# Thinning the semaphore waits of the mixture-of-experts group loop on the Scalar and Tensor engines

A Trainium2 kernel in raw Bass, reviewed for correctness before it was run.

## The reference

~~~python
import jax
import jax.numpy as jnp
from jax import lax
import numpy as np
D_MODEL = 1024
BATCH = 1
SEQ = 256
DEPTH = 2
HEAD_DIM = 64
ROPE_THETA = 10000.0
NORM_EPS = 1e-6
MOBA_HEADS = 8
MOBA_BLOCK = 256
MOBA_TOPK = 3
MOBA_Q_CHUNK = 128
MOBA_WIDTH = MOBA_HEADS * HEAD_DIM
RET_HEADS = 4
RET_QK_DIM = 64
RET_V_DIM = 128
RET_CHUNK = 128
RET_THETA = 10000.0
RET_QK_WIDTH = RET_HEADS * RET_QK_DIM
RET_V_WIDTH = RET_HEADS * RET_V_DIM
EVEN_IN_WIDTH = 3 * MOBA_WIDTH + 2 * RET_QK_WIDTH + 2 * RET_V_WIDTH
EVEN_MIX_WIDTH = MOBA_WIDTH + RET_V_WIDTH
DIL_HEADS = D_MODEL // HEAD_DIM
DIL_PATTERNS = ((128, 1), (512, 4), (2048, 16))
DIL_BLOCK = 128
ODD_IN_WIDTH = 3 * DIL_HEADS * HEAD_DIM
ODD_MIX_WIDTH = DIL_HEADS * HEAD_DIM
MOE_GROUPS = 4
MOE_EXPERTS_PER_GROUP = 8
MOE_EXPERTS = MOE_GROUPS * MOE_EXPERTS_PER_GROUP
MOE_TOPK = 2
MOE_HIDDEN = D_MODEL // 2
MOE_ROW_BLOCK = 128
kernel_name = 'hybrid_moba_retnet_dilated_hmoe'
def rms_norm(x, gain):
    xf = x.astype(jnp.float32)
    y = xf * lax.rsqrt(jnp.mean(xf * xf, axis=-1, keepdims=True) + NORM_EPS)
    return (y * gain.astype(jnp.float32)).astype(x.dtype)
def split_heads(t, n_heads):
    b, s, _ = t.shape
    return t.reshape(b, s, n_heads, -1).transpose(0, 2, 1, 3)
def merge_heads(t):
    b, h, s, d = t.shape
    return t.transpose(0, 2, 1, 3).reshape(b, s, h * d)
def rotary(x):
    s, dh = x.shape[2], x.shape[3]
    half = dh // 2
    inv_freq = 1.0 / (ROPE_THETA ** (jnp.arange(half, dtype=jnp.float32) * (2.0 / dh)))
    ang = jnp.arange(s, dtype=jnp.float32)[:, None] * inv_freq[None, :]
    cos, sin = jnp.cos(ang), jnp.sin(ang)
    xf = x.astype(jnp.float32)
    x1, x2 = xf[..., :half], xf[..., half:]
    return jnp.concatenate([x1 * cos - x2 * sin, x1 * sin + x2 * cos], axis=-1).astype(x.dtype)
def retnet_rotation(x):
    s, dk = x.shape[2], x.shape[3]
    half = dk // 2
    freq = 1.0 / (RET_THETA ** jnp.linspace(0.0, 1.0, half, dtype=jnp.float32))
    ang = jnp.arange(s, dtype=jnp.float32)[:, None] * freq[None, :]
    cos, sin = jnp.cos(ang), jnp.sin(ang)
    xf = x.astype(jnp.float32).reshape(x.shape[:-1] + (half, 2))
    xe, xo = xf[..., 0], xf[..., 1]
    out = jnp.stack([xe * cos - xo * sin, xe * sin + xo * cos], axis=-1)
    return out.reshape(x.shape).astype(x.dtype)
def moba_attention(q, k, v):
    b, h, s, dh = q.shape
    n_blk = -(-s // MOBA_BLOCK)
    sp = n_blk * MOBA_BLOCK
    pad = ((0, 0), (0, 0), (0, sp - s), (0, 0))
    q, k, v = jnp.pad(q, pad), jnp.pad(k, pad), jnp.pad(v, pad)
    scale = dh ** -0.5
    k_blocks = k.reshape(b, h, n_blk, MOBA_BLOCK, dh)
    v_blocks = v.reshape(b, h, n_blk, MOBA_BLOCK, dh)
    k_mean = k_blocks.astype(jnp.float32).mean(axis=3).astype(q.dtype)
    gate = jnp.einsum('bhsd,bhnd->bhsn', q, k_mean).astype(jnp.float32)
    q_blk = jnp.arange(sp) // MOBA_BLOCK
    fully_past = jnp.arange(n_blk)[None, :] < q_blk[:, None]
    gate = jnp.where(fully_past, gate, -jnp.inf)
    n_sel = min(MOBA_TOPK, n_blk)
    _, sel = lax.top_k(gate, n_sel)
    sel_ok = sel < q_blk[:, None]
    bi = jnp.arange(b)[:, None, None, None]
    hi = jnp.arange(h)[None, :, None, None]
    n_chunk = sp // MOBA_Q_CHUNK
    def chunk(c):
        q0 = c * MOBA_Q_CHUNK
        blk = q0 // MOBA_BLOCK
        qc = lax.dynamic_slice_in_dim(q, q0, MOBA_Q_CHUNK, axis=2)
        k_own = lax.dynamic_slice_in_dim(k, blk * MOBA_BLOCK, MOBA_BLOCK, axis=2)
        v_own = lax.dynamic_slice_in_dim(v, blk * MOBA_BLOCK, MOBA_BLOCK, axis=2)
        sel_c = lax.dynamic_slice_in_dim(sel, q0, MOBA_Q_CHUNK, axis=2)
        ok_c = lax.dynamic_slice_in_dim(sel_ok, q0, MOBA_Q_CHUNK, axis=2)
        k_sel = k_blocks[bi, hi, sel_c]
        v_sel = v_blocks[bi, hi, sel_c]
        qpos = q0 + jnp.arange(MOBA_Q_CHUNK)
        kpos = blk * MOBA_BLOCK + jnp.arange(MOBA_BLOCK)
        s_own = jnp.einsum('bhqd,bhkd->bhqk', qc, k_own).astype(jnp.float32) * scale
        s_own = jnp.where(kpos[None, :] <= qpos[:, None], s_own, -jnp.inf)
        s_sel = jnp.einsum('bhqd,bhqnkd->bhqnk', qc, k_sel).astype(jnp.float32) * scale
        s_sel = jnp.where(ok_c[..., None], s_sel, -jnp.inf)
        s_all = jnp.concatenate([s_own, s_sel.reshape(b, h, MOBA_Q_CHUNK, n_sel * MOBA_BLOCK)], axis=-1)
        p = jax.nn.softmax(s_all, axis=-1).astype(v.dtype)
        p_own = p[..., :MOBA_BLOCK]
        p_sel = p[..., MOBA_BLOCK:].reshape(b, h, MOBA_Q_CHUNK, n_sel, MOBA_BLOCK)
        return (jnp.einsum('bhqk,bhkd->bhqd', p_own, v_own)
                + jnp.einsum('bhqnk,bhqnkd->bhqd', p_sel, v_sel))
    out = lax.map(chunk, jnp.arange(n_chunk))
    return out.transpose(1, 2, 0, 3, 4).reshape(b, h, sp, dh)[:, :, :s]
def retention(q, k, v):
    b, h, s, dk = q.shape
    dv = v.shape[-1]
    c = RET_CHUNK
    n = s // c
    log_gamma = jnp.log(1.0 - 2.0 ** (-5.0 - jnp.arange(h, dtype=jnp.float32)))
    qf = q.astype(jnp.float32).reshape(b, h, n, c, dk)
    kf = k.astype(jnp.float32).reshape(b, h, n, c, dk) * (dk ** -0.5)
    vf = v.astype(jnp.float32).reshape(b, h, n, c, dv)
    pos = jnp.arange(c, dtype=jnp.float32)
    rel = pos[:, None] - pos[None, :]
    decay = jnp.where(rel >= 0, jnp.exp(log_gamma[:, None, None] * jnp.maximum(rel, 0.0)), 0.0)
    scores = jnp.einsum('bhnid,bhnjd->bhnij', qf, kf) * decay[None, :, None]
    intra = jnp.einsum('bhnij,bhnje->bhnie', scores, vf)
    k_tail = kf * jnp.exp(log_gamma[:, None] * (c - 1.0 - pos))[None, :, None, :, None]
    chunk_state = jnp.einsum('bhnjd,bhnje->nbhde', k_tail, vf)
    gamma_c = jnp.exp(log_gamma * c)[None, :, None, None]
    def step(r, u):
        return gamma_c * r + u, r
    _, r_prev = lax.scan(step, jnp.zeros((b, h, dk, dv), jnp.float32), chunk_state)
    q_head = qf * jnp.exp(log_gamma[:, None] * (pos + 1.0))[None, :, None, :, None]
    inter = jnp.einsum('bhnid,nbhde->bhnie', q_head, r_prev)
    y = (intra + inter).reshape(b, h, s, dv)
    mu = jnp.mean(y, axis=-1, keepdims=True)
    var = jnp.mean(jnp.square(y - mu), axis=-1, keepdims=True)
    return ((y - mu) * lax.rsqrt(var + NORM_EPS)).astype(v.dtype)
def dilated_branch(q, k, v, window, dil):
    b, h, s, dh = q.shape
    w_d = window // dil
    blk = DIL_BLOCK
    n_blk = -(-s // (dil * blk))
    length = n_blk * blk
    sp = length * dil
    pad = ((0, 0), (0, 0), (0, sp - s), (0, 0))
    q, k, v = jnp.pad(q, pad), jnp.pad(k, pad), jnp.pad(v, pad)
    def decimate(t):
        return t.reshape(b, h, length, dil, dh).transpose(0, 1, 3, 2, 4).reshape(b, h, dil, n_blk, blk, dh)
    def with_prev(t):
        prev = jnp.concatenate([jnp.zeros_like(t[:, :, :, :1]), t[:, :, :, :-1]], axis=3)
        return jnp.concatenate([prev, t], axis=4)
    qd = decimate(q)
    kc = with_prev(decimate(k))
    vc = with_prev(decimate(v))
    a = jnp.arange(blk)[:, None]
    e = jnp.arange(2 * blk)[None, :]
    dist = blk + a - e
    band = (dist >= 0) & (dist <= w_d)
    not_before_start = (jnp.arange(n_blk)[:, None, None] > 0) | (e >= blk)[None]
    mask = band[None] & not_before_start
    sc = jnp.einsum('bhrnqd,bhrnkd->bhrnqk', qd, kc).astype(jnp.float32) * (dh ** -0.5)
    sc = jnp.where(mask, sc, -jnp.inf)
    m = jnp.max(sc, axis=-1, keepdims=True)
    p = jnp.exp(sc - m)
    den = jnp.sum(p, axis=-1, keepdims=True)
    o = jnp.einsum('bhrnqk,bhrnkd->bhrnqd', (p / den).astype(v.dtype), vc)
    lse = (m + jnp.log(den))[..., 0]
    o = o.reshape(b, h, dil, length, dh).transpose(0, 1, 3, 2, 4).reshape(b, h, sp, dh)[:, :, :s]
    lse = lse.reshape(b, h, dil, length).transpose(0, 1, 3, 2).reshape(b, h, sp)[:, :, :s]
    return o, lse
def dilated_mixture(q, k, v):
    branches = [dilated_branch(q, k, v, w, d) for (w, d) in DIL_PATTERNS]
    lses = jnp.stack([l for (_, l) in branches], axis=0)
    wts = jax.nn.softmax(lses, axis=0)
    out = wts[0][..., None] * branches[0][0].astype(jnp.float32)
    for i in range(1, len(branches)):
        out = out + wts[i][..., None] * branches[i][0].astype(jnp.float32)
    return out.astype(q.dtype)
def even_mixer(h, w_in, w_out):
    proj = h @ w_in
    s1 = MOBA_WIDTH
    s2 = 2 * MOBA_WIDTH
    s3 = 3 * MOBA_WIDTH
    s4 = s3 + RET_QK_WIDTH
    s5 = s4 + RET_QK_WIDTH
    s6 = s5 + RET_V_WIDTH
    aq, ak, av, rq, rk, rv, rg = jnp.split(proj, [s1, s2, s3, s4, s5, s6], axis=-1)
    a_out = moba_attention(rotary(split_heads(aq, MOBA_HEADS)),
                           rotary(split_heads(ak, MOBA_HEADS)),
                           split_heads(av, MOBA_HEADS))
    r_out = retention(retnet_rotation(split_heads(rq, RET_HEADS)),
                      retnet_rotation(split_heads(rk, RET_HEADS)),
                      split_heads(rv, RET_HEADS))
    r_out = merge_heads(r_out) * jax.nn.silu(rg)
    return jnp.concatenate([merge_heads(a_out), r_out], axis=-1) @ w_out
def odd_mixer(h, w_in, w_out):
    q, k, v = jnp.split(h @ w_in, 3, axis=-1)
    o = dilated_mixture(rotary(split_heads(q, DIL_HEADS)),
                        rotary(split_heads(k, DIL_HEADS)),
                        split_heads(v, DIL_HEADS))
    return merge_heads(o) @ w_out
def hier_moe(h, w_group, b_group, w_fine, b_fine, w_gate, w_up, w_down):
    b, s, d = h.shape
    n_tok = b * s
    x2 = h.reshape(n_tok, d)
    g_logits = (x2 @ w_group).astype(jnp.float32) + b_group.astype(jnp.float32)
    g_prob = jax.nn.softmax(g_logits, axis=-1)
    g_val, grp = lax.top_k(g_prob, 1)
    f_logits = ((x2 @ w_fine).astype(jnp.float32) + b_fine.astype(jnp.float32)).reshape(
        n_tok, MOE_GROUPS, MOE_EXPERTS_PER_GROUP)
    f_in_group = jnp.take_along_axis(f_logits, grp[:, :, None], axis=1)[:, 0]
    top_v, top_i = lax.top_k(f_in_group, MOE_TOPK)
    gates = g_val * jax.nn.softmax(top_v, axis=-1)
    expert = grp * MOE_EXPERTS_PER_GROUP + top_i
    n_assign = n_tok * MOE_TOPK
    e_flat = expert.reshape(-1)
    t_flat = jnp.repeat(jnp.arange(n_tok, dtype=jnp.int32), MOE_TOPK)
    g_flat = gates.reshape(-1)
    order = jnp.argsort(e_flat)
    e_s, t_s, g_s = e_flat[order], t_flat[order], g_flat[order]
    counts = jnp.bincount(e_flat, length=MOE_EXPERTS)
    starts = jnp.cumsum(counts) - counts
    padded = ((counts + MOE_ROW_BLOCK - 1) // MOE_ROW_BLOCK) * MOE_ROW_BLOCK
    p_ends = jnp.cumsum(padded)
    p_starts = p_ends - padded
    dest = p_starts[e_s] + (jnp.arange(n_assign) - starts[e_s])
    n_blocks = -(-n_assign // MOE_ROW_BLOCK) + MOE_EXPERTS
    n_rows = n_blocks * MOE_ROW_BLOCK
    row_tok = jnp.zeros((n_rows,), jnp.int32).at[dest].set(t_s)
    row_gate = jnp.zeros((n_rows,), jnp.float32).at[dest].set(g_s)
    blk_start = jnp.arange(n_blocks) * MOE_ROW_BLOCK
    blk_exp = jnp.minimum(jnp.searchsorted(p_ends, blk_start, side='right'), MOE_EXPERTS - 1)
    def expert_block(args):
        tok, e = args
        xb = x2[tok]
        hid = jax.nn.silu(xb @ w_gate[e]) * (xb @ w_up[e])
        return hid @ w_down[e]
    ys = lax.map(expert_block, (row_tok.reshape(n_blocks, MOE_ROW_BLOCK), blk_exp)).reshape(n_rows, d)
    out = jnp.zeros((n_tok, d), jnp.float32).at[row_tok].add(ys.astype(jnp.float32) * row_gate[:, None])
    return out.astype(h.dtype).reshape(b, s, d)
def setup_inputs(seed: int = 0) -> dict:
    key = jax.random.key(seed)
    ks = jax.random.split(key, 17)
    n_even = (DEPTH + 1) // 2
    n_odd = DEPTH // 2
    def dense(k, shape, fan_in):
        return jax.random.normal(k, shape, jnp.float32) * (fan_in ** -0.5)
    def gain(k, shape):
        return 1.0 + 0.02 * jax.random.normal(k, shape, jnp.float32)
    return {
        'x': jax.random.normal(ks[0], (BATCH, SEQ, D_MODEL), jnp.float32),
        'mix_norm_even': gain(ks[1], (n_even, D_MODEL)),
        'w_in_even': dense(ks[2], (n_even, D_MODEL, EVEN_IN_WIDTH), D_MODEL),
        'w_out_even': dense(ks[3], (n_even, EVEN_MIX_WIDTH, D_MODEL), EVEN_MIX_WIDTH),
        'mix_norm_odd': gain(ks[4], (n_odd, D_MODEL)),
        'w_in_odd': dense(ks[5], (n_odd, D_MODEL, ODD_IN_WIDTH), D_MODEL),
        'w_out_odd': dense(ks[6], (n_odd, ODD_MIX_WIDTH, D_MODEL), ODD_MIX_WIDTH),
        'ffn_norm': gain(ks[7], (DEPTH, D_MODEL)),
        'w_router_group': dense(ks[8], (DEPTH, D_MODEL, MOE_GROUPS), D_MODEL),
        'b_router_group': 0.01 * jax.random.normal(ks[9], (DEPTH, MOE_GROUPS), jnp.float32),
        'w_router_expert': dense(ks[10], (DEPTH, D_MODEL, MOE_EXPERTS), D_MODEL),
        'b_router_expert': 0.01 * jax.random.normal(ks[11], (DEPTH, MOE_EXPERTS), jnp.float32),
        'w_expert_gate': dense(ks[12], (DEPTH, MOE_EXPERTS, D_MODEL, MOE_HIDDEN), D_MODEL),
        'w_expert_up': dense(ks[13], (DEPTH, MOE_EXPERTS, D_MODEL, MOE_HIDDEN), D_MODEL),
        'w_expert_down': dense(ks[14], (DEPTH, MOE_EXPERTS, MOE_HIDDEN, D_MODEL), MOE_HIDDEN),
        'final_norm': gain(ks[15], (D_MODEL,)),
    }
def reference(x, mix_norm_even, w_in_even, w_out_even, mix_norm_odd, w_in_odd, w_out_odd,
              ffn_norm, w_router_group, b_router_group, w_router_expert, b_router_expert,
              w_expert_gate, w_expert_up, w_expert_down, final_norm):
    h = x
    for layer in range(DEPTH):
        i = layer // 2
        if layer % 2 == 0:
            h = h + even_mixer(rms_norm(h, mix_norm_even[i]), w_in_even[i], w_out_even[i])
        else:
            h = h + odd_mixer(rms_norm(h, mix_norm_odd[i]), w_in_odd[i], w_out_odd[i])
        h = h + hier_moe(rms_norm(h, ffn_norm[layer]), w_router_group[layer], b_router_group[layer],
                         w_router_expert[layer], b_router_expert[layer], w_expert_gate[layer],
                         w_expert_up[layer], w_expert_down[layer])
    return rms_norm(h, final_norm)
_drawn_inputs = setup_inputs
def setup_inputs(seed=0):
    import zlib
    import numpy as np
    out = dict(_drawn_inputs(seed))
    spreads = {}
    factors = {'mix_norm_odd': 2.889,
     'b_router_group': 3.303,
     'b_router_expert': 3.07,
     'final_norm': 2.862}
    for name, (base, spread) in spreads.items():
        noise = np.random.default_rng([zlib.crc32(name.encode()), seed]).standard_normal(out[name].shape)
        drawn = base * np.exp(spread * noise) if base else spread * noise
        out[name] = jnp.asarray(drawn.astype(out[name].dtype))
    for name, factor in factors.items():
        out[name] = (out[name] * factor).astype(out[name].dtype)
    return out
~~~

## The kernel before

This version passed the check below.

Parts that the change does not touch are left out, as marked.

~~~python
from contextlib import ExitStack
import numpy as np
import concourse.bass as bass
from concourse import mybir
F32 = mybir.dt.float32
I32 = mybir.dt.int32
U32 = mybir.dt.uint32
ALU = mybir.AluOpType
ACT = mybir.ActivationFunctionType
AX = mybir.AxisListType
P = 128
D = 1024
SEQ = 256
T = SEQ // P
C = D // P
LAYERS = 2
HEAD = 64
NW = 6
HEADS = (8, 16)
RET = 4
ROTATED = (3, 4)
BLOCKS = ((0, 1, 3, 2, 4, 5), (0, 1, 2, 3, 4, 5))
EXPERTS = 32
GROUPS = 4
SLOTS = 32
GE = 3
FULL = EXPERTS // GE
TAIL = EXPERTS - FULL * GE
HID = 512
MAX_ROUNDS = SEQ // SLOTS
EPS = 1e-6
FAR = 3.0e38
UNIT = 4096
CONST_WIDTHS = (
# ... lines 35 to 39 left out
CONST_AT = {}
# ... lines 41 to 44 left out
CONST_COLS = _at
def shape_constants():
# ... lines 47 to 55 left out
    put("iota", np.tile(np.arange(32), (P, 1)))
    put("limits", np.tile(np.arange(8) * SLOTS, (P, 1)))
# ... lines 58 to 96 left out
def group_no(r, g):
    return r * (FULL + 1) + g
def expert_no(r, g, k):
    return r * EXPERTS + g * GE + k
def gu_count(r, g, k):
    return r * ((FULL + 1) * GE) + g * GE + (k + 1)
def arrivals(pos, r, g):
    per_round = FULL if pos in (4, 5, 8) else FULL + 1
    return (r * per_round + g + 1) * 16
DVE_GROUP = 1 + 3 * GE
DVE_ROUND = FULL * DVE_GROUP + 1 + 3 * TAIL + 1
def build(nc, x, mix_even, w_in_even, w_out_even, mix_odd, w_in_odd, w_out_odd, ffn_norm,
# ... lines 109 to 112 left out
    with ExitStack() as ctx:
        def sb(name, shape, dt=F32):
            return ctx.enter_context(nc.sbuf_tensor(name, shape, dt))
        def sem(name):
            return ctx.enter_context(nc.semaphore(name))
# ... lines 118 to 131 left out
        psum = [ctx.enter_context(nc.psum_tensor(f"bank{i}", [P, 512], F32)) for i in range(8)]
# ... lines 133 to 216 left out
        o_ready = sems("o_ready", LAYERS)
        o_turned = sems("o_turned", LAYERS)
        oT_ready = sems("oT_ready", LAYERS)
        mixed = sems("mixed", LAYERS)
        mix_added = sems("mix_added", LAYERS)
        dve_attn = sems("dve_attn", LAYERS)
        logits_done = sems("logits_done", LAYERS)
        gmax_ready = sems("gmax_ready", LAYERS)
        gexp_done = sems("gexp_done", LAYERS)
        assigned = sems("assigned", LAYERS)
        pos_done = sems("pos_done", LAYERS)
        rounds_ready = sems("rounds_ready", LAYERS)
        dve_route = sems("dve_route", LAYERS)
        onehot_ready = sems("onehot_ready", LAYERS)
        gated_turned = sems("gated_turned", LAYERS)
        gatedT_ready = sems("gatedT_ready", LAYERS)
        gathered = sems("gathered", LAYERS)
        xT_ready = sems("xT_ready", LAYERS)
        gate_up_done = sems("gate_up_done", LAYERS)
        gate_up_out = sems("gate_up_out", LAYERS)
        hid_ready = sems("hid_ready", LAYERS)
        hid_turned = sems("hid_turned", LAYERS)
        hidT_ready = sems("hidT_ready", LAYERS)
        down_done = sems("down_done", LAYERS)
        y_low = sems("y_low", LAYERS)
        y_high = sems("y_high", LAYERS)
        scattered = sems("scattered", LAYERS)
        added = sems("added", LAYERS)
        dve_moe = sems("dve_moe", LAYERS)
        n_items = [HEADS[0] + RET, HEADS[1]]
        n_rot = [ROTATED[l] * T for l in range(LAYERS)]
        block = ctx.enter_context(nc.Block())
        @block.sync
        def _(sp):
            gate_rows = w_gate.rearrange("l e (p c) n -> (l e) p (c n)", c=C)
            up_rows = w_up.rearrange("l e (p c) n -> (l e) p (c n)", c=C)
            down_rows = w_down.rearrange("l e (j p) n -> (l e) p j n", p=P)
            def load_group(l, r, g, experts, first_expert, after_attention=False):
                for k in range(experts):
                    if after_attention:
                        sp.wait_ge(proj_done[l], 2 * T * (k + 1))
                    else:
                        sp.wait_ge(gate_up_done[l], gu_count(r, g, k) - GE)
                    row = l * EXPERTS + first_expert + k
                    sp.dma_start(ring[:, 2 * k, :], gate_rows[row]).then_inc(e_arrived[l][2 * k], 16)
                    sp.dma_start(ring[:, 2 * k + 1, :], up_rows[row]).then_inc(e_arrived[l][2 * k + 1], 16)
                if after_attention:
                    sp.wait_ge(mixed[l], 2 * T)
                else:
                    sp.wait_ge(down_done[l], group_no(r, g))
                for k in range(experts):
                    row = l * EXPERTS + first_expert + k
                    sp.dma_start(ring[:, 6 + k, :].rearrange("p (j n) -> p j n", j=HID // P),
                                 down_rows[row]).then_inc(e_arrived[l][6 + k], 16)
            def load_round(l, r, after_attention=False):
                if after_attention:
                    load_group(l, r, 0, GE, 0, after_attention)
                with sp.Fori(int(after_attention), FULL) as g:
                    load_group(l, r, g, GE, g * GE)
                load_group(l, r, FULL, TAIL, FULL * GE)
            more = None
            for l in range(LAYERS):
                w_in_v = w_in[l][0].rearrange("(p c) n -> p c n", c=C)
                w_out_v = w_out[l][0].rearrange("(c p) n -> p c n", p=P)
                for j in range(NW):
                    if l:
                        sp.wait_ge(gate_up_done[l - 1],
                                   gu_count(more, FULL, j // 2))
                    b = BLOCKS[l][j]
                    sp.dma_start(ring[:, j, :].rearrange("p (c n) -> p c n", c=C),
                                 w_in_v[:, :, 512 * b:512 * b + 512]).then_inc(w_arrived[l][j], 16)
                if l:
                    sp.wait_ge(down_done[l - 1], group_no(more, FULL) + 1)
                for n in range(2):
                    sp.dma_start(ring[:, 6 + n, :].rearrange("p (c n) -> p c n", c=C),
                                 w_out_v[:, :, 512 * n:512 * n + 512]).then_inc(w_arrived[l][6 + n], 16)
                load_round(l, 0, after_attention=True)
                sp.wait_ge(rounds_ready[l], 1)
                more = sp.value_load(rounds_i[0:1, l:l + 1], min_val=0, max_val=MAX_ROUNDS - 1)
                with sp.If(more > 0):
                    with sp.Fori(1, more + 1) as r:
                        load_round(l, r)
            sp.wait_ge(xn_ready, 4 * T + T)
            sp.dma_start(out[0].rearrange("(t p) d -> p t d", p=P), xn_t).then_inc(out_stored, 16)
            sp.wait_ge(out_stored, 16)
        @block.gpsimd
        def _(pool):
            pool.memset(half_exp, -0.5).then_inc(pow_ready, 1)
            pool.wait_ge(pow_ready, 1)
            def rsqrt_norm(ph):
                pool.wait_ge(var_ready, ph + 1)
                pool.tensor_tensor(rstd, var, half_exp, ALU.pow).then_inc(pow_ready, 1)
            for l in range(LAYERS):
                rsqrt_norm(2 * l)
                if l == 0:
                    pool.wait_ge(ret_var, 1)
                    pool.tensor_tensor(rrstd, rvar, half_exp[:, 0:1].broadcast_to([P, 8]),
                                       ALU.pow).then_inc(ret_pow, 1)
                rsqrt_norm(2 * l + 1)
            rsqrt_norm(2 * LAYERS)
        @block.scalar
        def _(act):
            act.dma_start(h[:], x[0].rearrange("(t p) d -> p t d", p=P)).then_inc(c_loaded[1], 16)
            act.dma_start(cst[:], consts).then_inc(c_loaded[0], 16)
            for l in range(LAYERS):
                act.dma_start(gains[:, 2 * l, :], mix[l][0].rearrange("(p c) -> p c", c=C)).then_inc(c_loaded[2], 16)
                act.dma_start(gains[:, 2 * l + 1, :], ffn_norm[l].rearrange("(p c) -> p c", c=C)).then_inc(c_loaded[2], 16)
                act.dma_start(w_rt[:, l, :, 0:GROUPS], w_group[l].rearrange("(p c) e -> p c e", c=C)).then_inc(c_loaded[2], 16)
                act.dma_start(w_rt[:, l, :, GROUPS:], w_fine[l].rearrange("(p c) e -> p c e", c=C)).then_inc(c_loaded[2], 16)
                act.dma_start(b_rt[:, l, 0:GROUPS], b_group[l].partition_broadcast(P)).then_inc(c_loaded[2], 16)
                act.dma_start(b_rt[:, l, GROUPS:], b_fine[l].partition_broadcast(P)).then_inc(c_loaded[2], 16)
            def copy_qkT(l, s):
                act.wait_ge(rot_turned[l], s + 1)
                j, t = divmod(s, T)
                src = psum[4 + s % 2][:, :].rearrange("p (a s) -> p a s", a=4)
                cols = slice(P * t, P * t + P)
                if l == 0 and j == 2:
                    act.copy(qT[:, 4:6, cols], src[:, 0:2, :])
                    act.copy(kT[:, 4:6, cols], src[:, 2:4, :]).then_inc(qkT_ready[l], 1)
                else:
                    dst, a = ((qT, 0), (kT, 0))[j] if l == 0 else ((qT, 0), (qT, 4), (kT, 0), (kT, 4))[j]
                    act.copy(dst[:, a:a + 4, cols], src).then_inc(qkT_ready[l], 1)
            def copy_pT(l, i):
                act.wait_ge(p_turned[l], i + 1)
                if i >= 2:
                    act.wait_ge(pv_done[l], i - 1)
                act.copy(probT[i % 2], psum[2 + i % 2][:, 0:3 * P]).then_inc(pT_ready[l], 1)
            def experts_of(l, r, g, n):
                no = group_no(r, g)
                act.wait_ge(gated_turned[l], no + 1)
                act.wait_ge(scattered[l], no * 4)
                act.copy(gatedT[0:SLOTS * n, :], psum[5][0:SLOTS * n, 0:SEQ]).then_inc(gatedT_ready[l], 1)
                def copy_hidT(k):
                    act.wait_ge(hid_turned[l], expert_no(r, g, k) + 1)
                    act.copy(hidT[k], psum[4][:, 0:P]).then_inc(hidT_ready[l], 1)
                for k in range(n):
                    act.wait_ge(gate_up_done[l], gu_count(r, g, k))
                    act.wait_ge(hid_ready[l], expert_no(r, g, k) if k == 0 else expert_no(r, g, k) - 1)
                    bank = psum[2 + k % 2]
                    act.activation(eg[k % 2], bank[:, 0:P], ACT.Exp, scale=-1.0)
                    act.copy(gu[k % 2], bank[:, 0:2 * P]).then_inc(gate_up_out[l], 1)
                    if k:
                        copy_hidT(k - 1)
                copy_hidT(n - 1)
                act.wait_ge(down_done[l], no + 1)
                act.copy(y_sb[0:SLOTS * n, 0:512], psum[6][0:SLOTS * n, :]).then_inc(y_low[l], 1)
            for l in range(LAYERS):
                for s in range(NW * T + 2):
                    j, t = divmod(s, T)
                    if n_rot[l] <= s < NW * T:
                        act.wait_ge(proj_done[l], s + 1)
                        if l == 0 and j == NW - 1:
                            act.activation(rg[:, t, :], psum[s % 4][:, :], ACT.Exp, scale=-1.0).then_inc(rg_exp, 1)
                        else:
                            at = 512 * (j - ROTATED[l])
                            act.copy(v_sb[:, t, at:at + 512], psum[s % 4][:, :]).then_inc(bank_out[l][s % 4], 1)
                    if 0 <= s - 2 < n_rot[l]:
                        copy_qkT(l, s - 2)
                for i in range(HEADS[l] + 2):
                    if i < HEADS[l]:
                        act.wait_ge(negm_ready[l], i + 1)
                        b = prob[i % 3]
                        if l == 0:
                            act.activation(b[:, 0:P], b[:, 0:P], ACT.Exp, bias=negm[:, i, 0:1],
                                           accum_out=den[:, 0, i:i + 1])
                            act.activation(b[:, P:3 * P], b[:, P:3 * P], ACT.Exp, bias=negm[:, i, 1:2],
                                           accum_out=den[:, 1, i:i + 1]).then_inc(p_ready[l], 1)
                        else:
                            act.activation(b[:, 0:P], b[:, 0:P], ACT.Exp, bias=negm[:, i, 0:1])
                            act.activation(b[:, P:3 * P], b[:, P:3 * P], ACT.Exp, bias=negm[:, i, 1:2])\
                               .then_inc(exp_done[l], 1)
                    if i >= 2:
                        copy_pT(l, i - 2)
                for n in range(2 * T):
                    act.wait_ge(o_turned[l], n + 1)
                    t, q = divmod(n, 2)
                    act.copy(oT[:, 4 * q:4 * q + 4, P * t:P * t + P],
                             psum[n][:, :].rearrange("p (a s) -> p a s", a=4)).then_inc(oT_ready[l], 1)
                act.wait_ge(gmax_ready[l], 1)
                for t in range(T):
                    act.activation(expg[:, t, :], lg[:, t, 0:GROUPS], ACT.Exp, bias=gv[:, t:t + 1],
                                   accum_out=gv[:, 2 + t:3 + t])
                act.activation(gv[:, 4:6], gv[:, 6:8], ACT.Exp).then_inc(gexp_done[l], 1)
                if l == LAYERS - 1:
                    act.dma_start(gain_row, final_norm.partition_broadcast(P)).then_inc(fin_loaded, 16)
                act.wait_ge(rounds_ready[l], 1)
                more = act.value_load(rounds_i[0:1, l:l + 1], min_val=0, max_val=MAX_ROUNDS - 1)
                with act.Fori(0, more + 1) as r:
                    with act.Fori(0, FULL) as g:
                        experts_of(l, r, g, GE)
                    experts_of(l, r, FULL, TAIL)
        @block.tensor
        def _(pe):
            pe.wait_ge(c_loaded[0], 16)
            def turn_xn(ph):
                for t in range(T):
                    pe.wait_ge(xn_ready, ph * T + t + 1)
                    for q in range(2):
                        for c in range(4):
                            last = pe.transpose(psum[2 * t + q][:, P * c:P * c + P], xn_c[:, t, 4 * q + c, :], ident)
                        last.then_inc(xn_turned, 1)
            def project(l, s):
                j, t = divmod(s, T)
                pe.wait_ge(w_arrived[l][j], 16)
                if s >= 4:
                    pe.wait_ge(bank_out[l][s % 4], s // 4)
                for c in range(C):
                    last = pe.matmul(psum[s % 4][:, :], xnT[:, c, P * t:P * t + P],
                                     ring[:, j, 512 * c:512 * c + 512], start=(c == 0), stop=(c == C - 1))
                last.then_inc(proj_done[l], 1)
            def turn_rot(l, s):
                pe.wait_ge(rot_ready[l], s + 1)
                if s >= 2:
                    pe.wait_ge(qkT_ready[l], s - 1)
                for a in range(4):
                    last = pe.transpose(psum[4 + s % 2][:, P * a:P * a + P], rot[s % 3][:, P * a:P * a + P], ident)
                last.then_inc(rot_turned[l], 1)
            def scores(l, i):
                if 0 <= i - 2 < HEADS[l]:
                    pe.wait_ge(s_out[l], i - 1)
                elif i >= 2:
                    pe.wait_ge(ret_ready, i - 1 - HEADS[l])
                bank = psum[i % 2]
                if i < HEADS[l]:
                    a, lo = i // 2, HEAD * (i % 2)
                    q, k = qT[lo:lo + HEAD, a, :], kT[lo:lo + HEAD, a, :]
                    pe.matmul(bank[:, 0:P], q[:, 0:P], k[:, 0:P], start=True, stop=True)
                    last = pe.matmul(bank[:, P:3 * P], q[:, P:SEQ], k[:, :], start=True, stop=True)
                else:
                    i -= HEADS[l]
                    a, lo = 4 + i // 2, HEAD * (i % 2)
                    q, k = qT[lo:lo + HEAD, a, :], kT[lo:lo + HEAD, a, :]
                    pe.matmul(bank[:, 0:2 * P], k[:, 0:P], q[:, :], start=True, stop=True)
                    last = pe.matmul(bank[:, 2 * P:3 * P], k[:, P:SEQ], q[:, P:SEQ], start=True, stop=True)
                last.then_inc(s_done[l], 1)
            def turn_p(l, i):
                pe.wait_ge(p_ready[l], i + 1)
                if i >= 2:
                    pe.wait_ge(pT_ready[l], i - 1)
                for b in range(3):
                    last = pe.transpose(psum[2 + i % 2][:, P * b:P * b + P], prob[i % 3][:, P * b:P * b + P], ident)
                last.then_inc(p_turned[l], 1)
            def values(l, i):
                if i < HEADS[l]:
                    pe.wait_ge(pT_ready[l], i + 1)
                    w, at, pT = HEAD, HEAD * i, probT[i % 2]
                    banks, col = (psum[4 + 2 * (i // 8)], psum[5 + 2 * (i // 8)]), HEAD * (i % 8)
                    blocks = ((0, 0, 0), (1, 1, 0), (1, 2, 1))
                else:
                    n = i - HEADS[l]
                    pe.wait_ge(ret_ready, n + 1)
                    w, at, pT = P, 512 + P * n, prob[i % 3]
                    banks, col = (psum[6], psum[7]), P * n
                    blocks = ((0, 0, 0), (1, 1, 0), (1, 2, 1))
                for t, b, kt in blocks:
                    last = pe.matmul(banks[t][:, col:col + w], pT[:, P * b:P * b + P], v_sb[:, kt, at:at + w],
                                     start=(kt == 0), stop=(t == kt))
                last.then_inc(pv_done[l], 1)
            def experts_of(l, r, g, n):
                no = group_no(r, g)
                rows = SLOTS * n
                pe.wait_ge(onehot_ready[l], no + 1)
                pe.wait_ge(gatedT_ready[l], no)
                for t in range(T):
                    last = pe.transpose(psum[5][0:SLOTS * GE, P * t:P * t + P],
                                        gated[:, t, :, :].rearrange("p k s -> p (k s)"), ident)
                last.then_inc(gated_turned[l], 1)
                pe.wait_ge(added[l], no * 4)
                for c in range(C):
                    for t in range(T):
                        last = pe.matmul(psum[c // 4][:, rows * (c % 4):rows * (c % 4) + rows],
                                         xn_c[:, t, c, :], onehot[:, t, 0:n, :].rearrange("p k s -> p (k s)"),
                                         start=(t == 0), stop=(t == T - 1))
                    if c % 4 == 3:
                        last.then_inc(gathered[l], 1)
                pe.wait_ge(xT_ready[l], no * 2 + 2)
                def turn_hid(k):
                    e = expert_no(r, g, k)
                    pe.wait_ge(hid_ready[l], e + 1)
                    pe.wait_ge(hidT_ready[l], e)
                    pe.transpose(psum[4][:, 0:P], hid[k % 2], ident).then_inc(hid_turned[l], 1)
                for k in range(n):
                    e = expert_no(r, g, k)
                    pe.wait_ge(gate_up_out[l], e if k == 0 else e - 1)
                    pe.wait_ge(e_arrived[l][2 * k], arrivals(2 * k, r, g))
                    pe.wait_ge(e_arrived[l][2 * k + 1], arrivals(2 * k + 1, r, g))
                    bank = psum[2 + k % 2]
                    for c in range(C):
                        for j in range(4):
                            last = pe.matmul(
                                bank[32 * j:32 * j + 32, 0:2 * P].rearrange("p (a s) -> p a s", a=2),
                                xT[:, c, SLOTS * k:SLOTS * k + SLOTS],
                                ring[:, 2 * k:2 * k + 2, 512 * c + P * j:512 * c + P * j + P],
                                start=(c == 0), stop=(c == C - 1), tile_position=(0, 32 * j))
                    last.then_inc(gate_up_done[l], 1 if n == GE or k < n - 1 else 1 + GE - n)
                    if k:
                        turn_hid(k - 1)
                turn_hid(n - 1)
                for k in range(n):
                    pe.wait_ge(e_arrived[l][6 + k], arrivals(6 + k, r, g))
                pe.wait_ge(hidT_ready[l], expert_no(r, g, n))
                pe.wait_ge(y_low[l], no)
                pe.wait_ge(y_high[l], no)
                for j in range(HID // P):
                    for half in range(2):
                        for k in range(n):
                            last = pe.matmul(
                                psum[6 + half][32 * k:32 * k + 32, :], hidT[k][:, 32 * j:32 * j + 32],
                                ring[:, 6 + k, D * j + 512 * half:D * j + 512 * half + 512],
                                start=(j == 0), stop=(j == HID // P - 1), tile_position=(0, 32 * k))
                last.then_inc(down_done[l], 1)
                pe.wait_ge(y_low[l], no + 1)
                pe.wait_ge(y_high[l], no + 1)
                pe.wait_ge(gatedT_ready[l], no + 1)
                for q in range(4):
                    t, half = divmod(q, 2)
                    if q >= 2:
                        pe.wait_ge(added[l], no * 4 + (q - 1))
                    pe.matmul(psum[q % 2][:, :], gatedT[0:rows, P * t:P * t + P],
                              y_sb[0:rows, 512 * half:512 * half + 512], start=True, stop=True)\
                      .then_inc(scattered[l], 1)
            for l in range(LAYERS):
                turn_xn(2 * l)
                pe.wait_ge(xnT_ready, 4 * (2 * l) + 4)
                for s in range(NW * T + 2):
                    if s < NW * T:
                        project(l, s)
                    if 0 <= s - 2 < n_rot[l]:
                        turn_rot(l, s - 2)
                pe.wait_ge(qkT_ready[l], n_rot[l])
                for b in range(4):
                    pe.wait_ge(bank_out[l][b], 3)
                for i in range(n_items[l] + 3):
                    if i < n_items[l]:
                        scores(l, i)
                    if 0 <= i - 2 < HEADS[l]:
                        turn_p(l, i - 2)
                    if 0 <= i - 3:
                        values(l, i - 3)
                for n in range(2 * T):
                    t, q = divmod(n, 2)
                    pe.wait_ge(o_ready[l], T * 2 if l == 0 else T * 2)
                    for c in range(4):
                        last = pe.transpose(psum[n][:, P * c:P * c + P],
                                            o_sb[:, t, P * (4 * q + c):P * (4 * q + c) + P], ident)
                    last.then_inc(o_turned[l], 1)
                pe.wait_ge(oT_ready[l], 4)
                for n in range(2):
                    pe.wait_ge(w_arrived[l][6 + n], 16)
                    for t in range(T):
                        for c in range(C):
                            last = pe.matmul(psum[4 + 2 * n + t][:, :], oT[:, c, P * t:P * t + P],
                                             ring[:, 6 + n, 512 * c:512 * c + 512], start=(c == 0), stop=(c == C - 1))
                        last.then_inc(mixed[l], 1)
                pe.wait_ge(mix_added[l], 4)
                turn_xn(2 * l + 1)
                pe.wait_ge(xnT_ready, 4 * (2 * l + 1) + 4)
                pe.wait_ge(c_loaded[2], 12 * 16)
                for t in range(T):
                    for c in range(C):
                        last = pe.matmul(psum[4][:, 64 * t:64 * t + 36], xnT[:, c, P * t:P * t + P],
                                         w_rt[:, l, c, :], start=(c == 0), stop=(c == C - 1))
                last.then_inc(logits_done[l], 1)
                pe.wait_ge(assigned[l], 1)
                before, ones = const("before"), const("ones")
                pe.matmul(psum[5][:, 0:32], before, asg[:, 0, :], start=True, stop=True)
                pe.matmul(psum[5][:, 32:64], ones, asg[:, 0, :], start=True, stop=False)
                pe.matmul(psum[5][:, 32:64], before, asg[:, 1, :], start=False, stop=True)
                pe.matmul(psum[5][:, 64:96], ones, asg[:, 0, :], start=True, stop=False)
                pe.matmul(psum[5][:, 64:96], ones, asg[:, 1, :], start=False, stop=True).then_inc(pos_done[l], 1)
                pe.wait_ge(rounds_ready[l], 1)
                more = pe.value_load(rounds_i[0:1, l:l + 1], min_val=0, max_val=MAX_ROUNDS - 1)
                with pe.Fori(0, more + 1) as r:
                    with pe.Fori(0, FULL) as g:
                        experts_of(l, r, g, GE)
                    experts_of(l, r, FULL, TAIL)
        @block.vector
        def _(dve):
            norm_chain = Chain(dve, dve_norm)
            dve.wait_ge(c_loaded[1], 16)
            dve.wait_ge(c_loaded[0], 16)
            dve.wait_ge(c_loaded[2], 12 * 16)
            def normalise(ph):
                link = norm_chain.link
                for t in range(T):
                    last = dve.tensor_tensor_reduce(xn_t[:, t, :], h[:, t, :], h[:, t, :], 1.0, 0.0,
                                                    ALU.mult, ALU.add, sumsq[:, t:t + 1])
                link(last)
                dve.tensor_scalar(var, sumsq, 1.0 / D, EPS, ALU.mult, ALU.add).then_inc(var_ready, 1)
                dve.wait_ge(pow_ready, ph + 2)
                link(dve.tensor_tensor(newt, rstd, rstd, ALU.mult))
                link(dve.tensor_tensor(newt, newt, var, ALU.mult))
                link(dve.tensor_scalar(newt, newt, -0.5, 1.5, ALU.mult, ALU.add))
                link(dve.tensor_tensor(rstd, rstd, newt, ALU.mult))
                if ph == 2 * LAYERS:
                    dve.wait_ge(fin_loaded, 16)
                for t in range(T):
                    if ph < 2 * LAYERS:
                        dve.tensor_scalar(xn_c[:, t, :, :], h[:, t, :].rearrange("p (q c) -> p c q", c=C),
                                          rstd[:, t:t + 1], None, ALU.mult).then_inc(xn_ready, 1)
                    else:
                        dve.scalar_tensor_tensor(out=xn_t[:, t, :], in0=h[:, t, :], scalar=rstd[:, t:t + 1],
                                                 in1=gain_row, op0=ALU.mult, op1=ALU.mult).then_inc(xn_ready, 1)
                if ph == 2 * LAYERS:
                    return
                for n in range(2 * T):
                    t, q = divmod(n, 2)
                    dve.wait_ge(xn_turned, 4 * ph + n + 1)
                    dve.tensor_tensor(xnT[:, 4 * q:4 * q + 4, P * t:P * t + P],
                                      psum[n][:, :].rearrange("p (a s) -> p a s", a=4),
                                      gains[:, ph, 4 * q:4 * q + 4].unsqueeze(2).broadcast_to([P, 4, P]),
                                      ALU.mult).then_inc(xnT_ready, 1)
            def rotate(l, s, link):
                j, t = divmod(s, T)
                dve.wait_ge(proj_done[l], s + 1)
                if s >= 3:
                    dve.wait_ge(rot_turned[l], s - 2)
                kind = "ret" if l == 0 and j == 2 else "rope"
                form = "p (h d x) -> p h d x" if kind == "ret" else "p (h x d) -> p h x d"
                def halves(ap, n):
                    v = ap.rearrange(form, h=n, x=2)
                    return (v[:, :, :, 0], v[:, :, :, 1]) if kind == "ret" else (v[:, :, 0, :], v[:, :, 1, :])
                cos = const(kind + "_cos", T, HEAD)[:, t, :]
                sin = const(kind + "_sin", T, HEAD)[:, t, :]
                bank = psum[s % 4][:, :]
                dve.tensor_tensor(rot[s % 3].rearrange("p (h d) -> p h d", h=8),
                                  bank.rearrange("p (h d) -> p h d", h=8),
                                  cos.unsqueeze(1).broadcast_to([P, 8, HEAD]), ALU.mult)
                src, dst, sn = halves(bank, 8), halves(rot_tmp, 8), halves(sin, 1)
                for a in range(2):
                    last = dve.tensor_tensor(dst[a], src[1 - a], sn[a].broadcast_to([P, 8, HEAD // 2]), ALU.mult)
                last.then_inc(bank_out[l][s % 4], 1)
                dve.wait_ge(bank_out[l][s % 4], s // 4 + 1)
                dve.tensor_tensor(rot[s % 3], rot[s % 3], rot_tmp, ALU.add).then_inc(rot_ready[l], 1)
                dve.wait_ge(rot_ready[l], s + 1)
            def head_max(l, i, link):
                dve.wait_ge(s_done[l], i + 1)
                if i >= 3:
                    dve.wait_ge(p_turned[l], i - 2)
                mask = const("mask0" if l == 0 else "mask1")
                for t, cols in ((0, slice(0, P)), (1, slice(P, 3 * P))):
                    last = dve.tensor_tensor_reduce(prob[i % 3][:, cols], psum[i % 2][:, cols], mask[:, cols],
# ... lines 659 to 736 left out
            def experts_of(l, r, g, n, first_expert, base):
                chain = Chain(dve, dve_moe[l], base)
                no = group_no(r, g)
                cols = bass.ds(first_expert, n)
                chain.link(dve.tensor_tensor(
# ... lines 742 to 746 left out
                for q in range(2):
                    dve.wait_ge(gathered[l], no * 2 + (q + 1))
                    dve.tensor_tensor(xT[:, 4 * q:4 * q + 4, 0:SLOTS * n],
                                      psum[q][:, 0:4 * SLOTS * n].rearrange("p (a s) -> p a s", a=4),
                                      gains[:, 2 * l + 1, 4 * q:4 * q + 4].unsqueeze(2).broadcast_to([P, 4, SLOTS * n]),
                                      ALU.mult).then_inc(xT_ready[l], 1)
                for k in range(n):
                    e = expert_no(r, g, k)
                    dve.wait_ge(gate_up_out[l], e + 1)
                    if k >= 2:
                        dve.wait_ge(hid_turned[l], e - 1)
# ... lines 758 to 760 left out
                    chain.link(dve.tensor_tensor(eb, eb, gb[:, 0:P], ALU.mult))
                    dve.tensor_tensor(hid[k % 2], eb, gb[:, P:2 * P], ALU.mult).then_inc(hid_ready[l], 1)
                dve.wait_ge(down_done[l], no + 1)
                dve.tensor_copy(y_sb[0:SLOTS * n, 512:1024], psum[7][0:SLOTS * n, :]).then_inc(y_high[l], 1)
                for q in range(4):
                    t, half = divmod(q, 2)
                    dve.wait_ge(scattered[l], no * 4 + (q + 1))
                    hv = h[:, t, 512 * half:512 * half + 512]
                    dve.tensor_tensor(hv, hv, psum[q % 2][:, :], ALU.add).then_inc(added[l], 1)
                return chain.n
            for l in range(LAYERS):
# ... lines 772 to 784 left out
                for i in range(n_items[l] + 4):
                    if i < HEADS[l]:
                        head_max(l, i, link)
                    elif i < n_items[l]:
                        n = i - HEADS[l]
                        dve.wait_ge(s_done[l], i + 1)
                        if n < 3:
                            dve.wait_ge(p_turned[l], i - 2)
                        else:
                            dve.wait_ge(pv_done[l], i - 2)
                        dk = const("decay", RET, 2 * P)[:, n, :]
# ... lines 796 to 803 left out
                if l == 1:
                    head_norm(l, 1, link)
                else:
                    dve.wait_ge(pv_done[l], n_items[l])
                    for t in range(T):
# ... lines 809 to 843 left out
                with dve.Fori(0, more + 1) as r:
# ... lines 845 to 852 left out
                    assert FULL * DVE_GROUP + n + 1 == DVE_ROUND
                dve.wait_ge(added[l], group_no(more, FULL) * 4 + 4)
            normalise(2 * LAYERS)
_INS = ['x', 'mix_norm_even', 'w_in_even', 'w_out_even', 'mix_norm_odd', 'w_in_odd', 'w_out_odd', 'ffn_norm',
        'w_router_group', 'b_router_group', 'w_router_expert', 'b_router_expert', 'w_expert_gate',
        'w_expert_up', 'w_expert_down', 'final_norm']
def kernel(**inputs):
# ... lines 860 to 863 left out
    for name in _INS:
        a = np.ascontiguousarray(inputs[name])
        arrays[f"in_{name}"] = a
        args.append(nc.dram_tensor(f"in_{name}", a.shape, mybir.dt.from_np(a.dtype), kind="ExternalInput").ap())
    arrays["shape_consts"] = shape_constants()
    args.append(nc.dram_tensor("shape_consts", (P, CONST_COLS), F32, kind="ExternalInput").ap())
    args.append(nc.dram_tensor("out_0", (1, SEQ, D), F32, kind="ExternalOutput").ap())
# ... lines 871 to 874 left out
~~~

## The change

The change removes waits in both `experts_of` bodies that repeat an ordering the kernel already has. Each guarded the reuse of a buffer or PSUM bank from the previous expert group, and a wait that stays, directly or by a transitive chain through another engine, already covers the reuse. Waits that separate experts within one group stay, under `if k >= 2` or `if k`. The aim is fewer sequencer instructions per group with unchanged results.

~~~diff
--- before.py
+++ after.py
@@ -343,16 +343,16 @@
                 act.copy(probT[i % 2], psum[2 + i % 2][:, 0:3 * P]).then_inc(pT_ready[l], 1)
             def experts_of(l, r, g, n):
                 no = group_no(r, g)
                 act.wait_ge(gated_turned[l], no + 1)
-                act.wait_ge(scattered[l], no * 4)
                 act.copy(gatedT[0:SLOTS * n, :], psum[5][0:SLOTS * n, 0:SEQ]).then_inc(gatedT_ready[l], 1)
                 def copy_hidT(k):
                     act.wait_ge(hid_turned[l], expert_no(r, g, k) + 1)
                     act.copy(hidT[k], psum[4][:, 0:P]).then_inc(hidT_ready[l], 1)
                 for k in range(n):
                     act.wait_ge(gate_up_done[l], gu_count(r, g, k))
-                    act.wait_ge(hid_ready[l], expert_no(r, g, k) if k == 0 else expert_no(r, g, k) - 1)
+                    if k >= 2:
+                        act.wait_ge(hid_ready[l], expert_no(r, g, k) - 1)
                     bank = psum[2 + k % 2]
                     act.activation(eg[k % 2], bank[:, 0:P], ACT.Exp, scale=-1.0)
                     act.copy(gu[k % 2], bank[:, 0:2 * P]).then_inc(gate_up_out[l], 1)
                     if k:
@@ -475,14 +475,12 @@
             def experts_of(l, r, g, n):
                 no = group_no(r, g)
                 rows = SLOTS * n
                 pe.wait_ge(onehot_ready[l], no + 1)
-                pe.wait_ge(gatedT_ready[l], no)
                 for t in range(T):
                     last = pe.transpose(psum[5][0:SLOTS * GE, P * t:P * t + P],
                                         gated[:, t, :, :].rearrange("p k s -> p (k s)"), ident)
                 last.then_inc(gated_turned[l], 1)
-                pe.wait_ge(added[l], no * 4)
                 for c in range(C):
                     for t in range(T):
                         last = pe.matmul(psum[c // 4][:, rows * (c % 4):rows * (c % 4) + rows],
                                          xn_c[:, t, c, :], onehot[:, t, 0:n, :].rearrange("p k s -> p (k s)"),
@@ -492,13 +490,15 @@
                 pe.wait_ge(xT_ready[l], no * 2 + 2)
                 def turn_hid(k):
                     e = expert_no(r, g, k)
                     pe.wait_ge(hid_ready[l], e + 1)
-                    pe.wait_ge(hidT_ready[l], e)
+                    if k:
+                        pe.wait_ge(hidT_ready[l], e)
                     pe.transpose(psum[4][:, 0:P], hid[k % 2], ident).then_inc(hid_turned[l], 1)
                 for k in range(n):
                     e = expert_no(r, g, k)
-                    pe.wait_ge(gate_up_out[l], e if k == 0 else e - 1)
+                    if k >= 2:
+                        pe.wait_ge(gate_up_out[l], e - 1)
                     pe.wait_ge(e_arrived[l][2 * k], arrivals(2 * k, r, g))
                     pe.wait_ge(e_arrived[l][2 * k + 1], arrivals(2 * k + 1, r, g))
                     bank = psum[2 + k % 2]
                     for c in range(C):
@@ -514,10 +514,8 @@
                 turn_hid(n - 1)
                 for k in range(n):
                     pe.wait_ge(e_arrived[l][6 + k], arrivals(6 + k, r, g))
                 pe.wait_ge(hidT_ready[l], expert_no(r, g, n))
-                pe.wait_ge(y_low[l], no)
-                pe.wait_ge(y_high[l], no)
                 for j in range(HID // P):
                     for half in range(2):
                         for k in range(n):
                             last = pe.matmul(
~~~

## The check

The check is the build for the chip, then a run in the instruction-level simulator with its race detector on. The run must end, and the outputs must be finite and agree with the reference within bounds. The ways it can end:

A. it passes
B. a data race: two accesses to the same memory (SBUF, PSUM or DRAM) that nothing orders, a PSUM bank conflict among them
C. a semaphore race: a wait that different increments can meet, or an increment or clear that is not ordered with a wait and can change what the wait sees
D. deadlock or hang: instructions wait on each other for ever, whether the build finds the cycle, the simulator stops, or the run times out
E. NaN or inf turns up in an output or on the way
F. wrong values: finite, but they differ from the reference by more than the check allows
G. a read of memory that was never written or still holds another tile's data, or an access out of bounds
H. the build refuses the kernel: no space, an operand or instruction that the hardware rules do not allow, or a check of the builder such as low-precision accumulation
I. the chip stops the program with an error

## The review, before the run

No increment, operand or shape changes; only waits go. A new deadlock or a miscount is therefore excluded, and the question is whether each removed ordering survives elsewhere. `no` is 11r + g, and an expert's number is 32r + 3g + k. At `no` = 0 the dropped waits asked for 0 or less, so only later groups matter.

**Banks 0 and 1 (gather over scatter), dropped `added >= no*4`.**
- The last readers are the DVE adds for q = 2 and 3 of the previous group. The in-group waits reach only `no*4 + 2`, so they do not cover those two.
- The cover is `pe.wait_ge(onehot_ready[l], no + 1)`. No engine but DVE can raise that semaphore: the Pool, ACT, PE and SP bodies never touch it.
- The raise must come before DVE's `gathered` wait in the same group, or the old version would hang. It therefore follows the previous group's four adds in program order.
- A later DVE increment stands for earlier DVE reads elsewhere too: `rotate` reads a bank three times and increments only on the last read.
- This place deserves the least trust, because the increment itself is in an omitted line.

**`eg` and `gu`, dropped `hid_ready` for k = 0 and 1.**
- The previous readers are DVE's silu steps of the previous group.
- The chain is DVE hid, then DVE `xT_ready` (later in DVE order), then PE `wait_ge(xT_ready[l], no * 2 + 2)`, then `gate_up_done`, then ACT's wait.
- This needs transitivity through PE. The attention part already relies on that: ACT exponentiates `prob` in place, PE transposes it, and DVE overwrites it after `p_turned`.
- For k = 2 the wait is `e - 1`, which is k = 0's hid. That frees slot 0.

**`gatedT`, dropped `scattered` on ACT.** The previous scatter matmuls read it. ACT still waits for `gated_turned >= no + 1`, raised by a PE transpose issued after those matmuls. The Trainium skill's TensorE page says matmuls start and complete in program order.

**Bank 5, dropped `gatedT_ready >= no`.** PE already waited for `gatedT_ready[l], no + 1` before the previous group's scatter, which is the same value.

**Bank 4, dropped `hidT_ready` for k = 0.** PE waited for `hidT_ready[l], expert_no(r, g, n)` before the previous down projection. For a full group that is 32r + 3g + 3, the next group's first expert. For the tail it is 32r + 30 + 2 = 32(r + 1), the next round's first. For k = 1 and 2 the wait stays.

**Banks 2 and 3, dropped `gate_up_out` for k = 0 and 1.** ACT raises the last `hidT_ready` of a group after all of that group's `gu` copies. The same wait before the down projection therefore covers both banks, including the tail, which uses each bank once. k = 2 reuses bank 2 and still waits for `e - 1`, the copy of k = 0.

**Banks 6 and 7, dropped `y_low` and `y_high >= no`.** PE waited for both at `no + 1` before the previous scatter.

**Buffers whose waits did not change.**
- `y_sb` is written after `down_done` of the current group, which follows the previous scatter on PE.
- `hidT` is rewritten after `hid_turned`, which follows the previous down matmuls.
- `hid[0]` and `hid[1]` are rewritten after DVE's `down_done` wait of the previous group.
- `xT` and `onehot` are still fenced by `gathered`.
- The ring is still fenced by SP's waits on `gate_up_done` and `down_done`.

**Round boundary.** Group (r + 1, 0) follows (r, 10), with `no` = 11r + 11 = 11r + 10 + 1. Every argument of the form "PE already waited for no + 1" holds across it. The tail's extra `1 + GE - n` increment is unchanged.

**Semaphore order.** Each shortened wait is on a semaphore raised by one engine in program order. Values only rise, and there are no clears. The `if k` guards test Python integers, so every trip emits the same code.

**Numerics and uninitialised reads.** No arithmetic changed. If the orderings hold, every value is identical.

Chances: A 92%, B 5%, C 1%, D 0.5%, E 0.2%, F 0.6%, G 0.3%, H 0.3%, I 0.1%.

Forecast: A

## The result

The version passed the check.

## Which parts matter

Each of these was run through the same check:

- the change without its part at lines 354 to 354 (from `act.wait_ge(hid_ready[l], expert_no(r, g, k) if k == 0 else expert_no(`) of the kernel before: passed the check
- the change without its part at lines 496 to 496 (from `pe.wait_ge(hidT_ready[l], e)`) of the kernel before: passed the check
- the change without its part at lines 500 to 519 (from `pe.wait_ge(gate_up_out[l], e if k == 0 else e - 1)`) of the kernel before: passed the check

## Why

The version passed. Each removed wait is covered by a wait that stays or by one engine's program order, and the three runs that put one part back passed as well. With `FULL` = 10, `GE` = 3 and `TAIL` = 2, `group_no` is 11r + g and `expert_no` is 32r + 3g + k. In the first group of a layer every dropped wait asked for 0.

**Banks 0 and 1.** The gather overwrites banks that the previous group's last two DVE adds read. `pe.wait_ge(added[l], no * 4 + (q - 1))` reaches only two adds, so it is no cover. The cover is `pe.wait_ge(onehot_ready[l], no + 1)`: DVE must have passed its four adds before it builds the next group's one-hot. The increment and the `onehot` write are in omitted lines; the argument takes that write to stand at the head of DVE's `experts_of`, as the printed lines suggest. The version before needs the increment to follow this group's `onehot` write, because the gather reads `onehot` and no other printed wait orders that read. Raising it before the previous adds would let PE write a bank that DVE still reads (not run).

**`gatedT`.** The previous scatter matmuls read it. ACT rewrites it after `act.wait_ge(gated_turned[l], no + 1)`, and the transpose that raises this follows those matmuls on PE. The Trainium skill's TensorE page states that matmuls start and complete in program order. Hoisting the transposes above the scatter would remove this cover (not run).

**Banks 2, 3 and 4 across groups.** `pe.wait_ge(hidT_ready[l], expert_no(r, g, n))` stays. Its value is 32r + 3g + 3 for a full group and 32r + 32 for the tail, which is the next group's first expert number in both cases. ACT issues the last `copy_hidT(n - 1)` after all `Exp` and `gu` reads, so this one wait frees all three banks.

**Bank 4 within a group.** The wait kept under `if k:` is needed. ACT raises `gate_up_out` for k = 1 before it runs `copy_hidT(0)`. DVE can then finish `hid[1]`, and PE could transpose into bank 4 while ACT still reads k = 0 there. Dropping the wait for every k would open that race (not run).

**`eg` and `gu`.** For k = 0 and 1, the previous DVE reads precede DVE's `xT_ready`. PE waits for that before the matmuls that raise `gate_up_done`, on which ACT waits.

**Kept waits at k = 2.** They also look implied. PE runs `turn_hid(0)` first, whose `hid_ready` wait follows DVE's wait for k = 0's `gate_up_out`. ACT runs `copy_hidT(0)` first, whose `hid_turned` follows k = 0's `hid_ready`. Dropping them too is not run.

**Bank 5, banks 6 and 7.** PE waits for `gatedT_ready`, `y_low` and `y_high` at `no + 1` before each scatter. The removed waits asked for the same values one group later.

**What the runs show.** Restoring line 354, line 496, or lines 500 to 519 did not change the outcome. All three runs and the full change leave out the removed waits on `scattered`, `gatedT_ready` and `added`, so those were absent in all four of these passes. No run removed a wait that should matter, so none confirms which kept wait carries each chain.

**Not settled.** Nothing shown says whether `more` was above 0, so the step from group (r, 10) to (r + 1, 0) rests on arithmetic.

## On a chip

The PSUM page of the Trainium skill says that two engines on one bank and quadrant at once raise an error and that readers mostly get wrong data. The simulator pass does not measure whether, on silicon, a later DVE or ACT increment always stands for that engine's earlier PSUM reads; the strict FIFO queues that the same page gives speak for it but do not by themselves establish it, and no chip run is shown.

## The review in hindsight

The forecast was right. The deciding step was to name, for each removed wait, the last reader of the buffer and a remaining wait that follows it. It also found that the in-group `added` waits reach only `no*4 + 2` and that `onehot_ready` must do the work.

The argument for that chain has a gap. The review says that the raise must precede DVE's `gathered` wait and "therefore follows the previous group's four adds". A bound from above does not give a bound from below. The missing bound was available, if the omitted `onehot` write opens DVE's group as the printed lines suggest: the gather reads `onehot`, and in the version that passed only `onehot_ready` orders that read after the write for this group.

The sentence that PE and the others "never touch" `onehot_ready` is also loose. PE waits on it; what matters is that only DVE can raise it. Neither slip changed the outcome, and the review marked this place as the one to trust least.

## What to carry to other kernels

When a change removes waits, list for each buffer or bank the last access of the previous trip, and find a remaining wait whose increment comes after that access in the program order of the engine that made it, and which the engine making the new access passes first, directly or through a chain of waits. Program order alone is no such evidence for DMAs, whose completions are not first in, first out, nor for an increment carried by a nop with no covering wait or drain before it. Check the value with numbers at the short last group and at the loop boundary. Check a chain from both sides: the increment must come late enough to cover the old access, and early enough to be reached. A pass with the waits gone shows that the simulated run did not need them. Runs that put single waits back and still pass add that the rest of the change passes with them present, and neither kind of run shows which remaining wait is needed.
